# A change to a kernel

A Trainium2 kernel in raw Bass. Each change is traced through the code before it is run; then its result is given, and at the end why.

## The inputs

From the reference program:

~~~python
D_MODEL = 1024
BATCH = 1
SEQ = 512
DEPTH = 1
CTX_LEN = 256
GRID_W = 64
NORM_EPS = 1e-6
RW_HEAD = 64
RW_HEADS = D_MODEL // RW_HEAD
RW_DIM = RW_HEADS * RW_HEAD
RW_DECAY_LORA = 64
RW_AAA_LORA = 64
RW_GATE_LORA = 128
RW_GN_EPS = 64e-5
RW_COLS = 3 * RW_DIM + 2 * RW_DECAY_LORA + 2 * RW_AAA_LORA + RW_GATE_LORA
RW_SPLITS = (RW_DIM, 2 * RW_DIM, 3 * RW_DIM, 3 * RW_DIM + 2 * RW_DECAY_LORA, 3 * RW_DIM + 2 * RW_DECAY_LORA + 2 * RW_AAA_LORA)
SSM_DIM = 2 * D_MODEL
SSM_HEAD = 64
SSM_HEADS = SSM_DIM // SSM_HEAD
SSM_GROUPS = 4
SSM_HPG = SSM_HEADS // SSM_GROUPS
SSM_STATE = 128
SSM_CONV = 5
SSM_CHUNK = 128
SSM_BC = SSM_GROUPS * SSM_STATE
SSM_CONV_DIM = SSM_DIM + 2 * SSM_BC
SSM_COLS = SSM_DIM + SSM_CONV_DIM + 2 * SSM_HEADS
GATE_COLS = 2 * D_MODEL
N_IN = RW_COLS + SSM_COLS + GATE_COLS
IN_SPLITS = (RW_COLS, RW_COLS + SSM_COLS)
N_EXPERTS = 16
EXPERT_FF = 1024
EC_CAPACITY = 2
F32 = jnp.float32
DEPTH_2 = 2
N_MIXERS = 2
N_HGRN_LAYERS = DEPTH_2 // 2
def setup_inputs(seed=0):
    out = dict(first_inputs(seed))
    for name, value in second_inputs(seed + 1).items():
        if name != "x":
            out[name + "_2"] = value
    return out
def setup_inputs(seed=0):
    import zlib
    import numpy as np
    out = dict(_drawn_inputs(seed))
    spreads = {}
    factors = {'norm2_post': 8.0,
     'rw_w2': 3.039,
     'rw_a0': 3.124,
     'rw_ln_w': 6.165,
     'rw_ln_b': 5.531,
     'ssm_conv_b': 2.825,
     'ssm_d': 4.442,
     'ssm_norm': 4.393,
     'ctx_2': 3.279,
     'norm1_g_2': 4.995,
     'norm2_g_2': 2.816,
     'attn_q_gain_2': 8.0,
     'attn_k_gain_2': 8.0,
     'attn_sink_2': 8.0,
     'hgrn_o_gain_2': 8.0,
     'hgrn_lb_logits_2': 6.599,
     'ffn_conv_b_2': 8.0}
    for name, (base, spread) in spreads.items():
        noise = np.random.default_rng([zlib.crc32(name.encode()), seed]).standard_normal(out[name].shape)
        drawn = base * np.exp(spread * noise) if base else spread * noise
        out[name] = jnp.asarray(drawn.astype(out[name].dtype))
    for name, factor in factors.items():
        out[name] = (out[name] * factor).astype(out[name].dtype)
    return out
~~~

## The kernel

This version passes the check below. Parts that the changes do not touch are left out, as marked.

~~~python
from contextlib import ExitStack
import numpy as np
import concourse.bass as bass
from concourse import mybir
F32 = mybir.dt.float32
F32R = mybir.dt.float32r
ALU = mybir.AluOpType
ACT = mybir.ActivationFunctionType
AX = mybir.AxisListType.X
P = 128
BANK = 512
class Stage(ExitStack):
# ... lines 13 to 29 left out
CH = 128
# ... lines 31 to 34 left out
def rwkv(nc, pt, loras, params, edges, consts, ya):
# ... lines 36 to 40 left out
    with Stage(nc) as ctx:
        def sb(n, shape, dt=F32):
            return ctx.enter_context(nc.sbuf_tensor(f"rw_{n}", shape, dt))
# ... lines 44 to 52 left out
        ident, blockones, centre = sb("ident", [P, CH]), sb("blockones", [P, CH]), sb("centre", [P, CH])
# ... lines 54 to 67 left out
        st, sf = sb("st", [P, 5, 2, CH]), sb("sf", [P, 2, CH])
# ... lines 69 to 71 left out
        big = ctx.enter_context(nc.psum_tensor("rw_big", [P, 8, BANK], F32))
# ... lines 73 to 101 left out
        const_in, edge_in, raw_in, par_in = sem("const_in"), sem("edge_in"), sem("raw_in"), sem("par_in")
        cleared, edge_shifted, edge_done, shifted, centre_done, bonus_done = (sem(n) for n in ("cleared", "edge_shifted", "edge_done", "shifted", "centre_done", "bonus_done"))
        sq_done, piece_ready, piece_done = (sem(n) for n in ("sq_done", "piece_ready", "piece_done"))
        rstd_done, run_ready, decays_done, ops_ready = (sem(n) for n in ("rstd_done", "run_ready", "decays_done", "ops_ready"))
        g_ready, g_masked, tr_ready, tr_copied, eye_done = (sem(n) for n in ("g_ready", "g_masked", "tr_ready", "tr_copied", "eye_done"))
        t_ready, t_copied, xx_ready, x_updated = (sem(n) for n in ("t_ready", "t_copied", "xx_ready", "x_updated"))
        pv_ready, pv_copied, wu_ready, wu_copied, post_ready, post_done = (sem(n) for n in ("pv_ready", "pv_copied", "wu_ready", "wu_copied", "post_ready", "post_done"))
        hop_ready, hop_done, y_ready, ys_done, cent_ready, yq_done = (sem(n) for n in ("hop_ready", "hop_done", "y_ready", "ys_done", "cent_ready", "yq_done"))
        var_ready, yr_done, cent_used, bg_ready, out_done, stored = (sem(n) for n in ("var_ready", "yr_done", "cent_used", "bg_ready", "out_done", "stored"))
# ... lines 111 to 118 left out
        with nc.Block() as block:
# ... lines 120 to 494 left out
            def _(pe):
# ... lines 496 to 524 left out
                def outputs(i):
                    pe.wait_ge(hop_done, 4 * i + 4)
                    for c in range(4):
                        for d in range(2):
                            n = ORDER[d].index(c)
                            last = pe.matmul(big[:, Y, c * CH:(c + 1) * CH], st[:, n - 1, d], ar[:, d, c, 1], start=False, stop=c == 3 and d == 1)
                    last.then_inc(y_ready, 1)
# ... lines 532 to 557 left out
                def products(i, c):
                    for d in range(2):
                        if c:
                            pe.wait_ge(g_masked, 24 * i + 4 * c - 2 + 2 * d)
                        width = 2 * CH if c < 4 else CH
# ... lines 563 to 720 left out
def ssm(nc, pt, dt_bias, a_log, d_skip, params, consts, u_out):
    with Stage(nc) as ctx:
        def sb(n, shape, dt=F32):
            return ctx.enter_context(nc.sbuf_tensor(f"ss_{n}", shape, dt))
# ... lines 725 to 727 left out
        ident, tri, ones, one = sb("ident", [P, CH]), sb("tri", [P, 2, CH]), sb("ones", [P, CH]), sb("one", [P, 1])
# ... lines 729 to 743 left out
        big = ctx.enter_context(nc.psum_tensor("ss_big", [P, 8, 512], F32))
# ... lines 745 to 752 left out
        S = {n: sem(n) for n in names}
        def heads(ap):
            return ap.rearrange("p (h n) -> p h n", n=64)
        def kind(k, c, d, g):
            return kinds[:, k, c, d, GH * g:GH * g + GH].unsqueeze(2).to_broadcast([P, GH, 64])
# ... lines 758 to 762 left out
        def tiles(g, pair):
# ... lines 764 to 770 left out
        with nc.Block() as block:
            @block.sync
            def _(sp):
# ... lines 774 to 783 left out
                for dst, src in ((bias[:], dt_bias), (alog[:], a_log), (ident[:], consts["ident"]), (tri[:], consts["tri"]), (ones[:], consts["ones"]),
                                 (skip[:], d_skip), (par[:].rearrange("p (g t) n -> p g t n", g=NG), params.rearrange("g p t n -> p g t n"))):
                    sp.dma_start(dst, src).then_inc(S["const_in"], 16)
# ... lines 787 to 790 left out
                for g in range(NG):
# ... lines 792 to 794 left out
                    sp.dma_start(u_out[g * 4:g * 4 + 4].rearrange("a p t -> p a t"), ez[:]).then_inc(S["stored"], 16)
                    if g + 1 < NG:
                        load_z(g + 1)
                sp.wait_ge(S["stored"], 16 * NG)
            @block.vector
            def _(dve):
# ... lines 801 to 808 left out
                def silu(g, pair):
                    dve.wait_ge(S["sig_done"], 3 * g + pair + 1)
                    dve.tensor_tensor(tiles(g, pair), tiles(g, pair), ex_tiles(pair), ALU.mult).then_inc(S["silu_done"], 1)
# ... lines 812 to 814 left out
                dve.wait_ge(S["const_in"], 112)
# ... lines 816 to 846 left out
                for g in range(NG):
                    more = g + 1 < NG
                    for s, (n, d) in enumerate(steps):
# ... lines 850 to 860 left out
                        if n >= 2:
# ... lines 862 to 865 left out
                            dve.tensor_tensor(heads(tmp[:, m % 2]), heads(big[:, INTER, :]), kind(ECUM, c, d, g), ALU.mult).then_inc(S["tmp_done"], 1)
# ... lines 867 to 891 left out
            def _(act):
# ... lines 893 to 901 left out
                def gate(g, pair):
# ... lines 903 to 905 left out
                    act.activation(ex_tiles(pair), tiles(g, pair), ACT.Sigmoid).then_inc(S["sig_done"], 1)
# ... lines 907 to 917 left out
                def y_copy(g, k):
                    c = (2, 1, 3, 0)[k]
                    act.wait_ge(S["tmp_used"], 8 * g + 4 + k + 1)
                    act.copy(ys[:, c], big[:, c, :]).then_inc(S["ys_copied"], 1)
# ... lines 922 to 944 left out
                for g in range(NG):
# ... lines 946 to 974 left out
                    if g:
                        act.wait_ge(S["stored"], 16 * g)
# ... lines 977 to 983 left out
            def _(pool):
                pool.wait_ge(S["kinds_done"], 2)
                for g in range(NG):
                    tok = lambda c: heads(xtok[:, g % 2, 512 * c:512 * c + 512])
                    pool.wait_ge(S["tr_copied"], TURNS * g + 6)
                    for s, (n, d) in enumerate(steps):
                        c = ORDER[d][n]
                        if n < 5:
# ... lines 992 to 994 left out
                            pool.tensor_tensor(heads(xw[:, i % 2]), tok(c), kind(WJ, c, d, g), ALU.mult).then_inc(S["xw_done"], 1)
                        if s < 4:
                            if 4 * g + s >= 2:
                                pool.wait_ge(S["skip_done"], 4 * g + s - 1)
                            pool.tensor_tensor(heads(xs[:, s % 2]), tok(s), skip[:, GH * g:GH * g + GH].unsqueeze(2).to_broadcast([P, GH, 64]), ALU.mult).then_inc(S["xs_done"], 1)
                        if s == 3:
                            pool.wait_ge(S["tr_copied"], TURNS * g + 7)
                        if n >= 2:
# ... lines 1003 to 1005 left out
                            pool.tensor_tensor(heads(xdt[:, m % 2]), tok(c), kind(DT, c, d, g), ALU.mult).then_inc(S["xdt_done"], 1)
                            for half in range(2):
                                b = 2 * m + half
                                pool.wait_ge(S["exp_done"], b + 1)
                                pool.tensor_tensor(seg[:, b % 4], seg[:, b % 4], cbt[:, g % 2, c].unsqueeze(1).to_broadcast([P, 4, CH]), ALU.mult).then_inc(S["g_done"], 1)
            @block.tensor
            def _(pe):
# ... lines 1013 to 1043 left out
                pe.wait_ge(S["const_in"], 112)
# ... lines 1045 to 1059 left out
                for g in range(NG):
                    more = g + 1 < NG
                    pe.wait_ge(S["tr_copied"], TURNS * g + TURNS)
                    for s, (n, d) in enumerate(steps):
# ... lines 1064 to 1070 left out
                        if s in (2, 3):
                            if g and s == 2:
                                pe.wait_ge(S["out_done"], g)
                            for t in (2 * s - 4, 2 * s - 3):
                                pe.wait_ge(S["xs_done"], 4 * g + t + 1)
                                pe.matmul(big[:, t, :], ident[:], xs[:, t % 2], start=True, stop=False).then_inc(S["skip_done"], 1)
# ... lines 1077 to 1079 left out
                        if n >= 2:
# ... lines 1081 to 1101 left out
                            pe.matmul(big[:, c, :], ident[:], tmp[:, m % 2], start=False, stop=j >= 4).then_inc(S["tmp_used"], 1)
# ... lines 1103 to 1132 left out
N_EXP, CAP = 16, 64
def kept_at(nc):
    return -(-nc.sbuf_base // 32) * 32
def moe(nc, ht, router, w1, w3, w2, consts, out):
    KH = KD // 2
    PAIRS = N_EXP // 2
    with Stage(nc) as ctx:
        def sb(n, shape, dt=F32):
            return ctx.enter_context(nc.sbuf_tensor(f"ex_{n}", shape, dt))
# ... lines 1142 to 1150 left out
        wr, ident = sb("wr", [P, KD, N_EXP]), sb("ident", [P, P])
        pick, slots, slot_of = sb("pick", [N_EXP, PAIRS, P]), sb("slots", [P, CAP]), sb("slot_of", [P, 1])
# ... lines 1153 to 1163 left out
        big = ctx.enter_context(nc.psum_tensor("ex_big", [P, 8, 512], F32))
        S = {n: ctx.sem(f"ro_{n}") for n in (
            "loaded logits maxed exped aff_done rows_ready slots_done cols_ready hot_done ht_ready ht_copied ht_split xe_ready xe_copied sel_ready sel_done").split()}
# ... lines 1167 to 1171 left out
        stored = sem("stored")
# ... lines 1173 to 1179 left out
        with nc.Block() as block:
            @block.sync
            def _(sp):
                sp.dma_start(ident[:], consts["ident"]).then_inc(S["loaded"], 16)
# ... lines 1184 to 1200 left out
            def _(pe):
# ... lines 1202 to 1290 left out
                pe.wait_ge(back_done, KD * (PAIRS - 1))
                pe.wait_ge(S["sel_done"], PAIRS)
# ... lines 1293 to 1295 left out
            def _(act):
                for n in range(8):
                    act.wait_ge(S["ht_ready"], n + 1)
                    act.copy(htok_hi[:, n // 2, (n % 2) * 512:(n % 2) * 512 + 512], big[:, 2 + n % 6, :]).then_inc(S["ht_copied"], 1)
                act.wait_ge(S["maxed"], 1)
                act.activation(aff[:], aff[:], ACT.Exp).then_inc(S["exped"], 1)
                def gathered(n):
                    half, k = n // KD, n % KD
                    act.wait_ge(S["xe_ready"], n + 1)
                    act.copy(xe[:, k, half * 512:half * 512 + 512], big[:, gather_bank(n), :]).then_inc(S["xe_copied"], 1)
                for n in range(KD):
                    gathered(n)
                for e in range(N_EXP):
# ... lines 1309 to 1319 left out
                    for half in range(2):
                        act.copy(ye[64 * par:64 * par + 64, pair % 2, half * 512:half * 512 + 512], big[64 * half:64 * half + 64, 6 + par, :]).then_inc(ye_done, 1)
            @block.vector
            def _(dve):
# ... lines 1324 to 1333 left out
                dve.drain().then_inc(S["maxed"], 1)
                dve.wait_ge(S["exped"], 1)
                dve.tensor_reduce(mx[:], aff[:], AX, ALU.add)
                dve.drain()
                dve.reciprocal(mx[:], mx[:])
                dve.drain()
                dve.tensor_tensor(aff[:], aff[:], mx[:].unsqueeze(2).to_broadcast([P, 4, N_EXP]), ALU.mult)
# ... lines 1341 to 1359 left out
                for half in range(2):
                    for t in range(4):
                        dve.tensor_tensor(onehot[:, half, t].rearrange("p (e c) -> p e c", c=CAP), slot_t[:, t, 8 * half:8 * half + 8].unsqueeze(2).to_broadcast([P, 8, CAP]),
                                                 slots[:].unsqueeze(1).to_broadcast([P, 8, CAP]), ALU.is_equal).then_inc(S["hot_done"], 1)
# ... lines 1364 to 1397 left out
                add_back(N_EXP, PAIRS - 1, range(KD))
            @block.gpsimd
            def _(pool):
                for d in range(0, KD, 2):
                    pool.wait_ge(back_done, KD * (PAIRS - 1) + d + 2)
                    pool.dma_start(out[d * P:(d + 2) * P, :].rearrange("(k p) t -> p k t", p=P), res[:, d:d + 2]).then_inc(stored, 16)
                pool.wait_ge(stored, 16 * KD // 2)
HQ, HD = 16, 64
ATT_SCALE = HD ** -0.5
def attention(nc, qkv, sinks, gains, consts, o_out):
    GROUPS, BLOCKS = 4, 6
    PLAN = [("pair", n) for n in range(3)] + [("sums_q", 0), ("sums_k", 0)] + [("pair", n) for n in range(3, 7)] + [("turn", 0)] + [("pair", n) for n in range(7, 12)]
    slots = [("sums_q", 0, 0), ("sums_k", 0, 0), ("turn", 0, 0)]
    for grp in range(GROUPS):
        for kind, n in PLAN:
            if kind == "pair":
                slots.append((kind, grp, n))
            elif grp + 1 < GROUPS:
                slots.append((kind, grp + 1, 0))
    PAIRS = 12
    N_PAIRS = GROUPS * PAIRS
    with Stage(nc) as ctx:
        def sb(n, shape, dt=F32):
            return ctx.enter_context(nc.sbuf_tensor(f"at_{n}", shape, dt))
        ident, blockones, turn = sb("ident", [P, CH]), sb("blockones", [P, CH]), sb("turn", [P, CH])
        cos, sin, mask = sb("cos", [P, LAT]), sb("sin", [P, LAT]), sb("mask", [P, 3 * CH])
        ident_r, mask_r = sb("ident_r", [P, CH], F32R), sb("mask_r", [P, 3 * CH], F32R)
        sink, nsink, gain, eps = sb("sink", [P, HQ]), sb("nsink", [P, HQ]), sb("gain", [P, 2]), sb("eps", [P, 1])
        x = sb("x", [P, 2, 3, TOK])
        v = sb("v", [HD, 2, TOK])
        sq, rstd = sb("sq", [P, 3, TOK]), sb("rstd", [P, 3, TOK])
# ... lines 1429 to 1441 stand in the diff
            return n // BLOCKS, n % BLOCKS
        def index(s):
            return slots[s][1] * PAIRS + slots[s][2]
        def kind(s):
            return slots[s][0] if 0 <= s < len(slots) else None
        def window(b):
            lo, hi = max(0, b - 1), min(3, b + 1)
            return (lo, hi) if b < 4 else (0, -1)
        def local(b):
            lo, hi = window(b)
            return (hi - lo + 1) * CH
        def width(b):
            return local(b) + 256
        def keys(b):
            lo, hi = window(b)
            return list(range(lo, hi + 1)) + [4, 5]
        def turns(b):
            tiles = 2 * len(keys(b))
            return [range(k, min(k + 4, tiles)) for k in range(0, tiles, 4)]
# ... lines 1461 to 1469 left out
        def scores_of(s):
            w = width(pair_of(s)[1])
            return region(s, 0, 2 * max(w, 512)).rearrange("p (h w) -> p h w", h=2)[:, :, 0:w]
        def probs(s):
            w = width(pair_of(s)[1])
            return p[:, index(s) % 3, 0:2 * w].rearrange("p (h w) -> p h w", h=2)
        def stat(s, a, b):
            return st[:, index(s) % 4, a:b]
        STEPS = range(-2, len(slots) + 1)
        with nc.Block() as block:
            @block.sync
            def _(sp):
                def load(g):
                    if g >= 2:
                        sp.wait_ge(S["scores"], PAIRS * (g - 1))
# ... lines 1485 to 1489 left out
                for dst, src in ((blockones[:], consts["blockones"]), (ident[:], consts["ident"]), (gain[:], gains), (turn[:], consts["turn"])):
                    sp.dma_start(dst, src).then_inc(S["first_in"], 16)
                for dst, src in ((cos[:], consts["cos"]), (sin[:], consts["sin"]), (mask[:], consts["window"]), (sink[:], sinks)):
                    sp.dma_start(dst, src).then_inc(S["const_in"], 16)
                load(1)
                for g in range(GROUPS):
                    if g + 2 < GROUPS:
                        load(g + 2)
                    sp.wait_ge(S["o_copied"], PAIRS * (g + 1))
                    sp.dma_start(o_out[g * 256:(g + 1) * 256, :].rearrange("(a p) t -> p a t", p=P), o[:, g % 2]).then_inc(S[f"stored{g % 2}"], 16)
                for half in range(2):
                    sp.wait_ge(S[f"stored{half}"], 8 * GROUPS)
            @block.vector
            def _(dve):
                def consts_prepared():
                    dve.wait_ge(S["first_in"], 64)
                    dve.wait_ge(S["const_in"], 64)
                    dve.tensor_copy(ident_r[:], ident[:])
                    dve.tensor_copy(mask_r[:], mask[:])
                    dve.tensor_scalar(nsink[:], sink[:], -1.0, None, ALU.mult)
                    dve.drain().then_inc(S["consts_done"], 1)
                def normalize(g):
                    dve.wait_ge(S["rstd_done"], g + 1)
                    for k in range(3):
                        dve.scalar_tensor_tensor(x[:, g % 2, k], x[:, g % 2, k], gain[:, k // 2:k // 2 + 1], rstd[:, k], ALU.mult, ALU.mult)
                    dve.drain().then_inc(S["normed"], 1)
                def rope(s):
                    g = slots[s][1]
                    dve.wait_ge(S["turn_ready"], g + 1)
                    turned = region(s, 0, 1536).rearrange("p (k n) -> p k n", k=3)
                    dve.tensor_tensor(sq[:, :, 0:LAT], turned, sin[:].unsqueeze(1).to_broadcast([P, 3, LAT]), ALU.mult)
                    dve.drain()
                    dve.wait_ge(S["cos_done"], g + 1)
                    dve.tensor_tensor(x[:, g % 2, :, 0:LAT], rstd[:, :, 0:LAT], sq[:, :, 0:LAT], ALU.add)
                    dve.drain().then_inc(S["roped"], 1)
                def maxima(s):
                    h0 = 4 * slots[s][1] + 2 * pair_of(s)[0]
                    dve.wait_ge(S["scores"], index(s) + 1)
                    dve.tensor_reduce(stat(s, 0, 2), scores_of(s), AX, ALU.max)
                    dve.drain()
                    dve.scalar_tensor_tensor(stat(s, 2, 4), stat(s, 0, 2), -ATT_SCALE, nsink[:, h0:h0 + 2], ALU.mult, ALU.min)
                    dve.drain()
                    dve.tensor_tensor(stat(s, 4, 6), stat(s, 2, 4), sink[:, h0:h0 + 2], ALU.add)
                    dve.drain().then_inc(S["maxed"], 1)
                def denominators(s):
# ... lines 1535 to 1542 stand in the diff
                    n = index(s)
                    tiles = turns(pair_of(s)[1])[k]
                    dve.wait_ge(S["pt_ready"], turned_until[n] + k + 1)
# ... lines 1546 to 1563 stand in the diff
                        normalize(slots[s][1])
            @block.scalar
            def _(act):
                def square(g):
                    act.wait_ge(S[f"head_in{g % 2}"], 64 * (g // 2 + 1))
                    if g:
                        act.wait_ge(S["roped"], g)
                    act.activation(sq[:], x[:, g % 2], ACT.Square)
                    act.drain().then_inc(S["squares"], 1)
                def logs(s):
                    k, g, _ = slots[s]
                    if k == "sums_q":
                        act.wait_ge(S["sums_ready"], 2 * g + 1)
                        act.activation(rstd[:, 0:2], region(s, 0, 1536).rearrange("p (k n) -> p k n", k=2), ACT.Ln, scale=1.0 / HD, bias=eps[:]).then_inc(S["rstd_logs"], 1)
                        return
                    act.wait_ge(S["sums_ready"], 2 * g + 2)
                    act.activation(rstd[:, 2], region(s, 0, TOK), ACT.Ln, scale=1.0 / HD, bias=eps[:])
                    act.copy(vt[:, g % 2].rearrange("p c n -> p (c n)"), region(s, 1024, 1408)).then_inc(S["vt_copied"], 1)
                    act.drain()
                    act.activation(rstd[:], rstd[:], ACT.Exp, scale=-0.5)
                    act.drain().then_inc(S["rstd_done"], 1)
                def exponentials(s):
                    n = index(s)
                    act.wait_ge(S["maxed"], n + 1)
                    if n >= 3:
                        act.wait_ge(S["pt_ready"], turned_until[n - 2])
                    for h in range(2):
                        act.activation(probs(s)[:, h], scores_of(s)[:, h], ACT.Exp, scale=ATT_SCALE, bias=stat(s, 2 + h, 3 + h), accum_out=stat(s, 8 + h, 9 + h))
                    act.activation(stat(s, 6, 8), stat(s, 4, 6), ACT.Exp)
                    act.drain().then_inc(S["exped"], 1)
                def copy_turned(s):
                    n = index(s)
# ... lines 1596 to 1609 stand in the diff
                    if kind(s) == "pair" and len(turns(pair_of(s)[1])) > 1:
                        copy_turned(s)
                    if kind(s + 2) == "pair":
                        exponentials(s + 2)
                        if slots[s + 2][2] == 1 and slots[s + 2][1] + 1 < GROUPS:
                            square(slots[s + 2][1] + 1)
# ... lines 1616 to 1636 stand in the diff
                        cosines(slots[s][1])
            @block.tensor
            def _(pe):
                def set_free(s):
                    if s < 0:
                        return
                    k, g, _ = slots[s]
                    if k == "pair":
                        pe.wait_ge(S["exped"], index(s) + 1)
                    elif k == "sums_q":
                        pe.wait_ge(S["rstd_logs"], g + 1)
                    elif k == "sums_k":
                        pe.wait_ge(S["vt_copied"], g + 1)
                    else:
                        pe.wait_ge(S["roped"], g + 1)
                def sums(s):
                    k, g, _ = slots[s]
                    if k == "sums_q":
                        pe.wait_ge(S["squares"], g + 1)
                        for n, a, b, at in ((0, 0, 512, 0), (0, 512, TOK, 512), (1, 0, 256, TOK), (1, 256, TOK, 1024)):
                            last = pe.matmul(region(s, at, at + b - a), blockones[:], sq[:, n, a:b], start=True, stop=True)
                    else:
                        for a, b in ((0, 512), (512, TOK)):
                            pe.matmul(region(s, a, b), blockones[:], sq[:, 2, a:b], start=True, stop=True)
                        for c in range(6):
                            last = pe.transpose(region(s, 1024 + c * HD, 1024 + (c + 1) * HD), v[:, g % 2, c * CH:(c + 1) * CH], ident[0:HD, 0:HD])
                    last.then_inc(S["sums_ready"], 1)
                def quarter_turn(s):
                    g = slots[s][1]
                    pe.wait_ge(S["normed"], g + 1)
                    for k in range(3):
                        last = pe.matmul(region(s, 512 * k, 512 * k + 512), turn[:], x[:, g % 2, k, 0:LAT], start=True, stop=True)
                    last.then_inc(S["turn_ready"], 1)
                def scores(s):
                    g = slots[s][1]
                    a, b = pair_of(s)
                    w, lw, lo = width(b), local(b), window(b)[0]
                    pe.wait_ge(S["roped"], g + 1)
                    pe.wait_ge(S["consts_done"], 1)
# ... lines 1676 to 1680 left out
                    if w > 512:
                        product(0, lw + CH, w, LAT + CH, True).then_inc(S["shared_done"], 1)
                    if lw:
# ... lines 1684 to 1687 left out
                        if w > 512:
                            pe.wait_ge(S["shared_done"], sum(1 for n in range(index(s) + 1) if width(n % BLOCKS) > 512))
                        product(1, 0, lw, lo * CH, False)
                    if w > 512:
                        product(0, lw, lw + CH, LAT, True)
                        last = product(1, lw, w, LAT, True)
                    else:
                        product(0, lw, w, LAT, True)
                        last = product(1, lw, w, LAT, True)
                    last.then_inc(S["scores"], 1)
                def produce(s):
                    k = kind(s)
                    if k is None:
                        return
                    set_free(s - 2)
                    if k == "pair":
                        scores(s)
                    elif k == "turn":
                        quarter_turn(s)
                    else:
                        sums(s)
                def turned(s, k):
# ... lines 1710 to 1716 stand in the diff
                        if by_act:
                            pe.wait_ge(S["pt_copied_act"], by_act)
                    for q, tile in enumerate(tiles):
                        last = pe.transpose(big[:, T_BANK, q * CH:(q + 1) * CH], p[:, n % 3, tile * CH:(tile + 1) * CH], ident[:])
                    last.then_inc(S["pt_ready"], 1)
                def values(s, first):
                    n = index(s)
                    g, b = n // PAIRS, pair_of(s)[1]
                    tiles = keys(b)
                    cut = (len(tiles) + 1) // 2
                    if first:
                        by_dve, by_act = copies_until(n + 1, 0)
                        pe.wait_ge(S["pt_copied"], by_dve)
# ... lines 1730 to 1736 stand in the diff
                                             start=(k == 0), stop=(k == len(tiles) - 1))
                    if not first:
                        last.then_inc(S["pv_ready"], 1)
                pe.wait_ge(S["first_in"], 64)
                for s in STEPS:
                    groups = len(turns(pair_of(s)[1])) if kind(s) == "pair" else 0
                    if groups:
                        turned(s, 0)
                    produce(s + 2)
                    if groups > 1:
                        turned(s, 1)
                    if kind(s - 1) == "pair":
                        values(s - 1, True)
                    if groups > 2:
                        turned(s, 2)
                    if kind(s - 1) == "pair":
                        values(s - 1, False)
# ... lines 1754 to 1757 left out
class WeightUnits:
    def __init__(self, ctx, name, units, slots, size):
        nc = ctx.nc
        self.units, self.slots = units, slots
        self.w_hi = [ctx.enter_context(nc.sbuf_tensor(f"{name}_w_hi{s}", [P, size], F32R)) for s in range(slots)]
        self.w_raw, self.w_lo = zip(*(raw_and_low(ctx, f"{name}_w{s}", [P, size]) for s in range(slots)))
        self.loaded = [ctx.sem(f"{name}_w_loaded{s}") for s in range(slots)]
        self.hi_done, self.ready, self.used = (ctx.sem(f"{name}_{n}") for n in ("w_hi_done", "w_ready", "w_used"))
    def view(self, tiles, u):
        k, n = self.units[u].shape[1:]
        return tiles[u % self.slots][:, 0:k * n].rearrange("p (k n) -> p k n", k=k)
    def load(self, sp, u):
        if u < len(self.units):
            if u >= self.slots:
                sp.wait_ge(self.used, u - self.slots + 1)
            sp.dma_start(self.view(self.w_raw, u), self.units[u]).then_inc(self.loaded[u % self.slots], 16)
    def hi_part(self, act, u):
        if u < len(self.units):
            act.wait_ge(self.loaded[u % self.slots], 16 * (u // self.slots) + 16)
            act.copy(self.view(self.w_hi, u), self.view(self.w_raw, u)).then_inc(self.hi_done, 1)
# ... lines 1778 to 1781 left out
    def products(self, pe, u, acc, x_hi, x_lo, spans, k0=0, first=True, last=True, x_ready=None):
        pe.wait_ge(self.ready, u + 1)
        w_hi, w_lo = self.view(self.w_hi, u), self.view(self.w_lo, u)
        tiles = w_hi.shape[1]
        for k in range(tiles):
            if x_ready is not None:
                pe.wait_ge(x_ready, k0 + k + 1)
            for part, xs in ((w_hi, x_hi), (w_hi, x_lo), (w_lo, x_hi)):
                for a, b in spans:
                    op = pe.matmul(acc[:, a:b], part[:, k], xs[:, k0 + k, a:b], start=(first and k == 0 and part is w_hi and xs is x_hi),
                                   stop=(last and k == tiles - 1 and part is w_lo))
        op.then_inc(self.used, 1)
        return op
def ffn_chain(nc, name, tokens, o_in, w_o, x_in, up, conv, down, x_out, gate_mod, first, second, tail=()):
# ... lines 1796 to 1810 left out
    with Stage(nc) as ctx:
        def sb(n, shape, dt=F32):
            return ctx.enter_context(nc.sbuf_tensor(f"{name}_{n}", shape, dt))
# ... lines 1814 to 1837 left out
        rstd_done = [sem("o_rstd"), sem("d_rstd")]
        scaled = [sem("h_scaled"), sem("t_scaled")]
# ... lines 1840 to 1850 left out
        with nc.Block() as block:
# ... lines 1852 to 1908 left out
            def _(act):
# ... lines 1910 to 1916 left out
                def norm(p, f):
# ... lines 1918 to 1920 left out
                    act.activation(rstd[:], rstd[:], ACT.Exp, scale=-0.5).then_inc(rstd_done[p], 1)
                    for k in range(KD):
                        act.wait_ge(scaled[p], k + 1)
# ... lines 1924 to 1927 left out
                        act.copy(x_hi[:, k], sq[k % 3]).then_inc(shifted[p], 1)
                w.hi_part(act, 0)
                for c in range(4):
                    act.wait_ge(in_loaded[c], 16)
                    k = slice(2 * c, 2 * c + 2)
                    act.copy(x_hi[:, k], o_raw[:, k]).then_inc(in_hi, 1)
# ... lines 1934 to 1954 left out
                for k in range(FT):
                    act.wait_ge(value_done, k + 1)
                    act.copy(a_buf[:, k], ff[:, k]).then_inc(ff_hi, 1)
# ... lines 1958 to 1964 left out
                for j, (dst, g, toks) in enumerate(outs):
                    w.hi_part(act, H0 + j + 2)
                    if j % 2 == 0:
# ... lines 1968 to 1970 left out
                        act.copy(ff[:, j % 8, 0:toks], acc[(D0 + KD + j) % 3][:, 0:toks]).then_inc(t_out[0], 1)
            @block.vector
            def _(dve):
# ... lines 1974 to 1983 left out
                def norm(p):
                    dve.wait_ge(rstd_done[p], 1)
                    for k in range(KD):
                        if k >= 3:
                            dve.drain()
                        dve.tensor_tensor(sq[k % 3], x[:, k], rstd[:], ALU.mult).then_inc(scaled[p], 1)
# ... lines 1990 to 2008 left out
                    dve.scalar_tensor_tensor(fac[:, 1, s], mod[:, 0, first["scale"]:first["scale"] + KD, s], 1.0, gains[:, 0], ALU.add, ALU.mult)
                    dve.tensor_copy(fac[:, 2, s], mod[:, 0, GATE2:GATE2 + KD, s])
                    if to_tail:
                        dve.scalar_tensor_tensor(fac[:, 3, s], mod[:, 1, second["scale"]:second["scale"] + KD, s], 1.0, gains[:, 1], ALU.add, ALU.mult)
# ... lines 2013 to 2071 left out
class RowNorm:
    def __init__(self, ctx, name, count, sq, rstd, sums, ones, eps, on_pe=False):
        self.count, self.sq, self.rstd, self.sums, self.ones, self.eps, self.on_pe = count, sq, rstd, sums, ones, eps, on_pe
        self.taken = ctx.sem(f"{name}_sq_taken")
# ... lines 2076 to 2080 left out
    def square(self, act, k, src):
        if k == self.count - 1:
            act.preload_act_table_set("natural_log")
        if k >= 3:
            act.wait_ge(self.taken if self.on_pe else self.added, k - 2)
# ... lines 2086 to 2091 left out
    def total(self, pe, spans):
        if self.on_pe:
            for k in range(self.count):
# ... lines 2095 to 2097 left out
                last.then_inc(self.taken if k < self.count - 1 else self.summed, 1)
# ... lines 2099 to 2106 left out
    def root(self, act, n):
# ... lines 2108 to 2110 left out
        act.activation(self.rstd, self.rstd, ACT.Exp, scale=-0.5).then_inc(self.rooted, 1)
def merge_chain(nc, name, ya, w_a, yb, b_gain, w_b, gates, w_out, x_in, x_out, h, mods, post, gain, ones_in):
# ... lines 2113 to 2119 left out
    with Stage(nc) as ctx:
        def sb(n, shape, dt=F32):
            return ctx.enter_context(nc.sbuf_tensor(f"{name}_{n}", shape, dt))
# ... lines 2123 to 2147 left out
        consts_done, a_hi_done, a_ready, ga_done, gb_done = (sem(n) for n in ("consts_done", "a_hi_done", "a_ready", "ga_done", "gb_done"))
        a_taken, b_taken, b_scaled, b_hi_done, b_ready = (sem(n) for n in ("a_taken", "b_taken", "b_scaled", "b_hi_done", "b_ready"))
        m_hi_done, m_ready, o_taken, x_done, h_scaled, x_stored = (sem(n) for n in (
            "m_hi_done", "m_ready", "o_taken", "x_done", "h_scaled", "x_stored"))
        ml = b_raw[:, KD:KB]
        with nc.Block() as block:
# ... lines 2154 to 2175 left out
            def _(pe):
# ... lines 2177 to 2190 left out
                for c in range(KD):
                    if c >= 3:
                        pe.wait_ge(o_taken, c - 2)
# ... lines 2194 to 2197 left out
            def _(act):
                def b_part(k):
                    act.wait_ge(b_scaled, k + 1)
                    act.activation(b_hi[:, k], b_raw[:, k], ACT.Identity, scale=b_gains[:, k:k + 1]).then_inc(b_hi_done, 1)
                w.hi_part(act, 0)
                for c in range(4):
                    act.wait_ge(a_in[c], 16)
                    k = slice(2 * c, 2 * c + 2)
                    act.copy(a_hi[:, k], a_raw[:, k]).then_inc(a_hi_done, 1)
# ... lines 2207 to 2210 left out
                act.wait_ge(consts_done, 1)
# ... lines 2212 to 2223 left out
                for c in range(KD):
# ... lines 2225 to 2228 left out
                    if c:
                        act.wait_ge(b_taken, c)
                        act.copy(m_hi[:, c - 1], m_raw[:, c - 1]).then_inc(m_hi_done, 1)
                act.wait_ge(b_taken, KD)
                act.copy(m_hi[:, KD - 1], m_raw[:, KD - 1]).then_inc(m_hi_done, 1)
                for c in range(KD):
                    w.hi_part(act, W0 + c + 2)
                    act.wait_ge(o_taken, c + 1)
# ... lines 2237 to 2246 left out
            def _(dve):
# ... lines 2248 to 2267 left out
                dve.drain().then_inc(consts_done, 1)
# ... lines 2269 to 2298 left out
                for c in range(KD):
                    w.lo_part(dve, W0 + c + 2)
                    dve.wait_ge(w.used, W0 + c + 1)
                    dve.tensor_copy(ml[:, c], acc[(KB + c) % 3][:]).then_inc(o_taken, 1)
# ... lines 2303 to 2322 left out
class ModulationRows:
# ... lines 2324 to 2326 left out
        sb = lambda n, shape: ctx.enter_context(nc.sbuf_tensor(f"{name}_{n}", shape, F32))
# ... lines 2328 to 2334 left out
    def load_vectors(self, sp):
        sp.dma_start(self.vec[:], self.cond_rows.unsqueeze(0).to_broadcast([P, 3, D])).then_inc(self.vec_in, 16)
# ... lines 2337 to 2356 left out
def norm_chain(nc, name, tokens, x_in, x_out, mods, kinds, gain, shift, scale, ones_in, tail, post=None, rows=None):
# ... lines 2358 to 2363 left out
    with Stage(nc) as ctx:
        def sb(n, shape, dt=F32):
            return ctx.enter_context(nc.sbuf_tensor(f"{name}_{n}", shape, dt))
# ... lines 2367 to 2382 left out
        loaded, consts_done, x_done, scaled, shifted, h_ready, out_free = (sem(n) for n in (
# ... lines 2384 to 2408 left out
        with nc.Block() as block:
# ... lines 2410 to 2455 left out
            def evict(eng, copy, j):
# ... lines 2457 to 2460 left out
                copy(stage[:, j % 8, 0:toks], acc[j % 3][:, 0:toks]).then_inc(t_out[evictor(j)], 1)
# ... lines 2462 to 2564 left out
def hgrn(nc, hp, lb_logits, gain, consts, out):
    LEVELS = 7
    ORDER = ((4, 5, 0, 1, 2, 3), (5, 4, 3, 2, 1, 0))
    with Stage(nc) as ctx:
        def sb(n, shape, dt=F32):
            return ctx.enter_context(nc.sbuf_tensor(f"hg_{n}", shape, dt))
        def sem(n):
            return ctx.sem(f"hg_{n}")
        ident, ones = sb("ident", [P, CH]), sb("ones", [P, CH])
# ... lines 2574 to 2588 left out
        big = ctx.enter_context(nc.psum_tensor("hg_big", [P, 8, BANK], F32))
# ... lines 2590 to 2592 left out
        logits_in, ident_in, span_in, const_in = (sem(n) for n in ("logits_in", "ident_in", "span_in", "const_in"))
# ... lines 2594 to 2599 left out
        o_ready, o_copied, sum_ready, rstd_done, out_done, stored = (sem(n) for n in ("o_ready", "o_copied", "sum_ready", "rstd_done", "out_done", "stored"))
        FILLS, PAIRS = 12, 8
# ... lines 2602 to 2619 left out
        with nc.Block() as block:
# ... lines 2621 to 2657 left out
            def _(act):
# ... lines 2659 to 2693 left out
                def squares(i):
# ... lines 2695 to 2835 left out
            def _(pe):
# ... lines 2837 to 2921 left out
                def outputs(i):
                    pe.wait_ge(st_done, 5 * i + 5)
                    pe.wait_ge(sel_done, PAIRS * i + PAIRS)
                    for c in range(4):
                        dst = big[:, Y, c * CH:(c + 1) * CH]
                        for d in range(2):
                            pe.matmul(dst, state[:, d, ORDER[d].index(c)], qd[:, d, c], start=d == 0, stop=False)
                        last = pe.matmul(dst, vt[:, c], a[:, c], start=False, stop=True)
                    last.then_inc(o_ready, 1)
# ... lines 2931 to 2962 left out
def modulation(nc, name, w, cond, consts, out, groups):
    QUARTERS, COLS = 4, 4
    SLOTS = 2
    with Stage(nc) as ctx:
        sb = lambda n, shape: ctx.enter_context(nc.sbuf_tensor(f"{name}_{n}", shape, F32))
        sem = lambda n: ctx.sem(f"{name}_{n}")
        w_slot = [sb(f"w{s}", [P, KD, BANK]) for s in range(SLOTS)]
        x, ident, fold = sb("x", [P, KD, 2]), sb("ident", [P, P]), sb("fold", [P, 2])
# ... lines 2971 to 2976 left out
        x_loaded, x_ready, acc_ready, sums_ready, turned_ready, res_done, stored = (sem(n) for n in (
# ... lines 2978 to 3040 left out
def shape_constants():
# ... lines 3042 to 3068 left out
    inv=(np.float32(10000.0)**(-np.arange(16,dtype=f)/np.float32(16))).astype(f)
# ... lines 3070 to 3092 left out
def program(nc, a, out):
# ... lines 3094 to 3097 left out
    def tiles(t, tokens, cols=4):
# ... lines 3099 to 3138 left out
    def tiled(w, width=512):
# ... lines 3140 to 3206 left out
~~~

## The check

Each version is built for the chip and then run in the instruction-level simulator with its race detector on. The run must end, and the outputs must be finite and agree with the reference within bounds. A version can fail by a data race, a semaphore race, a deadlock, NaN or inf, wrong values, a read of memory that it has not written, or a refusal by the build. The simulator fills memory that was never written with NaN and refuses most reads of bytes that still belong to an earlier tile. The race detector takes semaphore waits and drains, with what follows from them, as order. Queue order serves between TensorE's matmuls and transposes, except in the row-tile case below; on another engine it does not order a compute instruction's write after an earlier compute instruction's read, whatever the distance. It also counts as data races, when nothing orders them, two engines on one PSUM bank and 32-partition quadrant, reads included; two matmuls from different row tiles of one tiling mode into one bank and quadrant; and two Pool instructions in which different Q7 cores both read or both write the same 16 partitions, the cores being counted from each operand's start partition. A wait on an engine's compute instruction covers its earlier compute instructions. Most reads of SBUF or PSUM bytes last written under another tensor's name are refused, padding included.

## Change 1, to the kernel above

~~~diff
--- before.py
+++ after.py
@@ -1429,13 +1429,15 @@
         vt = sb("vt", [P, 2, 6, HD])
         p = sb("p", [P, 3, 1280])
         pt_s = sb("pt", [P, 2, 1280])
-        st = sb("st", [P, 4, 12])
+        st = sb("st", [P, 4, 10])
+        inv = sb("inv", [P, 3, 2, HD])
+        o_t = sb("o_t", [P, 2, 2, CH])
         o = sb("o", [P, 2, 2, TOK])
         big = ctx.enter_context(nc.psum_tensor("at_big", [P, 8, 512], F32))
         flat = big[:].rearrange("p b n -> p (b n)")
         T_BANK, O_BANK = 6, 7
         S = {n: ctx.sem(f"at_{n}") for n in (
-            "first_in const_in eps_done head_in0 head_in1 consts_done squares sums_ready rstd_logs rstd_done vt_copied normed turn_ready cos_done roped shared_done scores maxed exped den_done scaled "
+            "first_in const_in eps_done head_in0 head_in1 consts_done squares sums_ready rstd_logs rstd_done vt_copied normed turn_ready cos_done roped shared_done scores maxed exped den_done o_taken "
             "pt_ready pt_copied pt_copied_act pv_ready o_copied stored0 stored1").split()}
         def pair_of(s):
             _, grp, n = slots[s]
@@ -1535,8 +1537,17 @@
                     dve.wait_ge(S["exped"], index(s) + 1)
                     dve.tensor_tensor(stat(s, 0, 2), stat(s, 8, 10), stat(s, 6, 8), ALU.add)
                     dve.drain()
-                    dve.reciprocal(stat(s, 10, 12), stat(s, 0, 2))
-                    dve.drain().then_inc(S["den_done"], 1)
+                    if index(s) >= 3:
+                        dve.wait_ge(S["pv_ready"], index(s) - 2)
+                    dve.reciprocal(inv[:, index(s) % 3], stat(s, 0, 2).unsqueeze(2).to_broadcast([P, 2, HD])).then_inc(S["den_done"], 1)
+                def outputs(s):
+                    n = index(s)
+                    a, b = pair_of(s)
+                    g = n // PAIRS
+                    dve.wait_ge(S["o_taken"], n + 1)
+                    if g >= 2 and n % PAIRS == 0:
+                        dve.wait_ge(S[f"stored{g % 2}"], 16 * (g // 2))
+                    dve.tensor_tensor(o[:, g % 2, a, b * CH:(b + 1) * CH], o_t[:, n % 2, 0], o_t[:, n % 2, 1], ALU.mult).then_inc(S["o_copied"], 1)
                 def copy_turned(s, k):
                     if k == 1:
                         return
@@ -1546,18 +1557,20 @@
                     dve.tensor_copy(pt_s[:, n % 2, tiles[0] * CH:(tiles[-1] + 1) * CH], big[:, T_BANK, 0:len(tiles) * CH]).then_inc(S["pt_copied"], 1)
                 dve.memset(eps[:], 1e-6).then_inc(S["eps_done"], 1)
                 consts_prepared()
-                for s in STEPS:
+                for s in range(-2, len(slots) + 2):
                     groups = len(turns(pair_of(s)[1])) if kind(s) == "pair" else 0
                     if groups:
                         copy_turned(s, 0)
-                    if kind(s + 1) == "pair":
-                        denominators(s + 1)
+                    if kind(s - 2) == "pair":
+                        outputs(s - 2)
                     if kind(s + 2) == "pair":
                         maxima(s + 2)
                     elif kind(s + 2) == "turn":
                         rope(s + 2)
                     for k in range(1, groups):
                         copy_turned(s, k)
+                    if kind(s) == "pair":
+                        denominators(s)
                     if kind(s + 2) == "sums_k" and slots[s + 2][1] == 0:
                         normalize(0)
                     if kind(s) == "sums_k" and slots[s][1]:
@@ -1596,14 +1609,12 @@
                     tiles = turns(pair_of(s)[1])[1]
                     act.wait_ge(S["pt_ready"], turned_until[n] + 2)
                     act.copy(pt_s[:, n % 2, tiles[0] * CH:(tiles[-1] + 1) * CH], big[:, T_BANK, 0:len(tiles) * CH]).then_inc(S["pt_copied_act"], 1)
-                def outputs(s):
+                def taken(s):
                     n = index(s)
-                    a, b = pair_of(s)
-                    g = n // PAIRS
                     act.wait_ge(S["pv_ready"], n + 1)
-                    if g >= 2 and n % PAIRS == 0:
-                        act.wait_ge(S[f"stored{g % 2}"], 16 * (g // 2))
-                    act.copy(o[:, g % 2, a, b * CH:(b + 1) * CH], big[:, O_BANK, 0:CH]).then_inc(S["o_copied"], 1)
+                    if n >= 2:
+                        act.wait_ge(S["o_copied"], n - 1)
+                    act.copy(o_t[:, n % 2].rearrange("p h q -> p (h q)"), big[:, O_BANK, 0:2 * CH]).then_inc(S["o_taken"], 1)
                 act.wait_ge(S["eps_done"], 1)
                 square(0)
                 for s in STEPS:
@@ -1616,21 +1627,14 @@
                     elif kind(s + 2) in ("sums_q", "sums_k"):
                         logs(s + 2)
                     if kind(s - 1) == "pair":
-                        outputs(s - 1)
+                        taken(s - 1)
             @block.gpsimd
             def _(pool):
                 def cosines(g):
                     pool.wait_ge(S["normed"], g + 1)
                     pool.wait_ge(S["consts_done"], 1)
                     pool.tensor_tensor(rstd[:, :, 0:LAT], x[:, g % 2, :, 0:LAT], cos[:].unsqueeze(1).to_broadcast([P, 3, LAT]), ALU.mult).then_inc(S["cos_done"], 1)
-                def scale(s):
-                    w = width(pair_of(s)[1])
-                    pool.wait_ge(S["den_done"], index(s) + 1)
-                    for h in range(2):
-                        pool.tensor_tensor(probs(s)[:, h], probs(s)[:, h], stat(s, 10 + h, 11 + h).to_broadcast([P, w]), ALU.mult).then_inc(S["scaled"], 1)
                 for s in STEPS:
-                    if kind(s + 1) == "pair":
-                        scale(s + 1)
                     if kind(s + 2) == "sums_k" and slots[s + 2][1] == 0:
                         cosines(0)
                     if kind(s) == "sums_k" and slots[s][1]:
@@ -1710,7 +1714,7 @@
                     n = index(s)
                     b = pair_of(s)[1]
                     tiles = turns(b)[k]
-                    pe.wait_ge(S["scaled"], 2 * n + 1 + tiles[-1] // len(keys(b)))
+                    pe.wait_ge(S["exped"], n + 1)
                     if turned_until[n] + k:
                         by_dve, by_act = copies_until(n, k)
                         pe.wait_ge(S["pt_copied"], by_dve)
@@ -1730,7 +1734,9 @@
                         pe.wait_ge(S["pt_copied_act"], by_act)
                         pe.wait_ge(S["vt_copied"], g + 1)
                         if n:
-                            pe.wait_ge(S["o_copied"], n)
+                            pe.wait_ge(S["o_taken"], n)
+                        pe.wait_ge(S["den_done"], n + 1)
+                        pe.transpose(big[:, O_BANK, CH:2 * CH], inv[:, n % 3].rearrange("p h d -> p (h d)"), ident[:])
                     for k in range(*((0, cut) if first else (cut, len(tiles)))):
                         for h in range(2):
                             last = pe.matmul(big[64 * h:64 * h + 64, O_BANK, 0:CH], vt[:, g % 2, tiles[k]], pt_s[:, n % 2, (h * len(tiles) + k) * CH:(h * len(tiles) + k + 1) * CH],
~~~

### Trace

1. The hunks in order.
- Allocations: `st` shrinks to 10 columns; new `inv` [P,3,2,64] and `o_t` [P,2,2,128]; semaphore `scaled` becomes `o_taken`.
- DVE `denominators`: the reciprocal goes, broadcast, into `inv[:, n % 3]` after a `pv_ready` wait. A new DVE `outputs` multiplies the halves of `o_t` into `o` (`o_taken`, `stored`, `o_copied`).
- DVE loop: one more trip; `outputs(s - 2)` added; `denominators` moves from s+1 to s, after the copies.
- ACT: `outputs` becomes `taken`, copying bank 7 columns 0:256 into `o_t[:, n % 2]`.
- Pool: `scale` is removed, with its `den_done` wait and the `scaled` increments.
- PE `turned`: waits on `exped` instead of `scaled`.
- PE `values`: waits on `o_taken` and `den_done`, then transposes `inv` into bank 7 columns 128:256.

2. Legality and space. SBUF grows by 1536 + 2048 bytes per partition less 32; the total cannot be formed from the printed lines. The transpose is fp32 [128,128] into fp32 PSUM, 512 bytes inside bank 7. ACT reads PSUM, and DVE reads two SBUF operands from partition 0. A stride-0 broadcast input on DVE addresses only a free dimension. The highest `stat` column is now 9, inside 10. Each new operand sits in a memory its engine may use.

3. Values. `inv[q, h, d]` = 1/den[q,h]. Transposed, partition 64h+d, column q holds 1/den[q,h]. The value matmuls put head h on partitions 64h..64h+63, column q, so the product matches elementwise. Unnormalised probabilities are at most 1, because the bias is min(-scale·max, -sink). The layout agrees.

4. Written-bits in bank 7. The transpose is issued before the k=0 matmuls. Those carry `start=(k == 0)`, which the Trainium skill, page "PSUM — Partial Sum Buffer", says clears bits over bank and quadrant but leaves data. Columns 128:256 survive, and no transpose falls inside an open group, since it runs only under `if first:`. Accumulation is intact. The transpose contracts over 128 rows like the value matmuls, so no second row tile is involved.

5. Bank 7 between engines. The transpose of pair n follows `pe.wait_ge(S["o_taken"], n)`, the copy of pair n-1. ACT's copy follows `pv_ready >= n + 1`, raised by the last matmul, issued after the transpose. DVE no longer needs bank 7. Both directions have a wait.

6. `inv` and `o_t`. `inv` slot n%3 is written for n = 0, 1, 2 without waiting. For n=3 the wait is `pv_ready >= 1`, the end of values(0), which read slot 0. For n=47 it is 45, pair 44, slot 2. The PE read follows `den_done >= n + 1`, attached to the reciprocal. `o_t` slot n%2: `taken(2)` waits for `o_copied >= 1`, outputs(0); `taken(47)` waits for 46, outputs(45). DVE reads after `o_taken >= n + 1`. The `stored` wait moved intact, and SP still waits for 12(g+1). Every first read has its writer ordered ahead.

7. Progress. Slots: 0–2 are set-up, pairs 0–2 sit at 3–5, `sums_q`/`sums_k` at 6–7, pairs 3–6 at 8–11, `turn` at 12, pairs 7–11 at 13–17. The last group has 12 slots; the total is 3+45+12 = 60. Step s on DVE needs `o_taken` of slot s-2, from ACT step s-1, which needs values(s-2) from PE step s-1, which needs `den_done` from DVE step s-2. `denominators(s)` needs `exped` from ACT step s-2 and a `pv_ready` from PE step s-2 or earlier. All dependencies point backwards. The last pair, slot 59, gets `outputs` at s=61, the final value of `range(-2, 62)`. Counts reach 48 with no cycle.

8. `p` reuse. Pool no longer touches `p`. PE reads after `exped >= n + 1`, and `exponentials` for n waits for `pt_ready >= turned_until[n - 2]`, read as all turns of pairs up to n-3; its definition is left out. The removal leaves this ring ordered as before.

9. `st` reuse, four slots, now that `denominators(m)` runs one step later. It reads `stat(0..1)` in the reciprocal, and columns 6–9 in the add. The drain after the reciprocal is gone. Does `maxima(m+4)`, which rewrites columns 0–1 of the same slot, overtake it? `maxima(m+4)` is at step ≥ s+2. At step s+1, `maxima` or `rope` drains, or `denominators(s+1)` drains. For s=5 (pair 2), `maxima(8)` at step 6 drains. For s=11 (pair 6), step 12 has `maxima(14)`. A drain always lies between.

10. ACT writes columns 6–9 in `exponentials(m+4)` after `maxed >= m+5`, raised at DVE step (slot of m+4)-2. With consecutive pairs, m at slot s, that step is s+2, later than `denominators(s)` at step s, and ends in a drain. Example: pair 7 at slot 13, pair 11 at slot 17, `maxima(17)` at step 15. The read is covered.

11. `denominators(m)` writes columns 0–1, earlier read by `maxima(m)`, which drained. It follows `exped >= m + 1`. ACT reads only columns 2–5 there. `maxima(m+4)` overwrites columns 2–5, read by `exponentials(m)`; DVE waited on `exped >= m + 1` at step s, before step s+2. That wait now comes one step later than before, yet still ahead of the write.

12. `o` and `pt_s`. `outputs` writes disjoint blocks of `o`; the store reads after `o_copied`. `pt_s` slot n%2 is rewritten by DVE `copy_turned(s, 0)` after `pt_ready` for pair n. Is values(n-2), its reader, finished? PE issued values(s-2) in step s-1 or earlier, before `turned(s, 0)`, and a wait on an engine's compute instruction covers its earlier compute instructions. ACT's copy has the same cover. `inv` rewrites by DVE of its own earlier write are ordered through `den_done` and `pv_ready`.

13. Semaphores. `o_copied` now has only DVE as incrementer, `o_taken` only ACT, `den_done` only DVE, each by one per pair. No wait can be met by two sources. The removed `scaled` chain told PE that `denominators` was done; PE now gets that from `den_done`. Score regions are still released by `exped` in `set_free`.

14. Weighing. No fault followed from the printed lines. The riskiest new access is the transpose into bank 7 beside the value accumulation; `pe.wait_ge(S["o_taken"], n)` closes it against ACT, and its position before `start=(k == 0)` closes the written-bits question. Remaining uncertainty lies in SBUF space and the broadcast reciprocal at build. The forecast is a pass.

Verdict before the run: it passes the check (chance of passing: 85 in 100).

### Result

The version passed the check. It also gave the right result on a Trainium2 chip.

## Why change 1 passed

A near version failed with a data race:

~~~text
PsumBankConflict: PSUM bank conflict (core 0): Activation READ(at_big) and the earlier PE WRITE(at_big) both use PSUM bank 7, partitions 0-31, and nothing orders them: the earlier instruction is PE instruction #16079 and engine Activation is only synchronized with PE instructions through #16076.
Prior Instruction I-28569 :  PE Matmult out=[dt.float32@at_big_set+3584:[[4096, 64], [1, 128]]] in=[dt.float32@at_pt_set+128:[[2560, 128], [1, 128]], dt.float32@at_vt_set+64:[[768, 128], [1, 64]]] start_tensor_calc=False stop_tensor_calc=False tile_size=(128, 64) tile_position=(0, 0) 
[cut]
~~~

From that version to this one (the hunks that bear on the fault; 4 others are left out):

~~~diff
--- before.py
+++ after.py
@@ -1545,9 +1545,8 @@
                     a, b = pair_of(s)
                     g = n // PAIRS
-                    dve.wait_ge(S["inv_copied"], n + 1)
-                    dve.wait_ge(S["pv_ready"], n + 1)
+                    dve.wait_ge(S["o_taken"], n + 1)
                     if g >= 2 and n % PAIRS == 0:
                         dve.wait_ge(S[f"stored{g % 2}"], 16 * (g // 2))
-                    dve.tensor_tensor(o[:, g % 2, a, b * CH:(b + 1) * CH], big[:, O_BANK, 0:CH], inv_t[:, n % 2], ALU.mult).then_inc(S["o_copied"], 1)
+                    dve.tensor_tensor(o[:, g % 2, a, b * CH:(b + 1) * CH], o_t[:, n % 2, 0], o_t[:, n % 2, 1], ALU.mult).then_inc(S["o_copied"], 1)
                 def copy_turned(s, k):
                     if k == 1:
@@ -1611,10 +1610,10 @@
                     act.wait_ge(S["pt_ready"], turned_until[n] + 2)
                     act.copy(pt_s[:, n % 2, tiles[0] * CH:(tiles[-1] + 1) * CH], big[:, T_BANK, 0:len(tiles) * CH]).then_inc(S["pt_copied_act"], 1)
-                def inverses(s):
+                def taken(s):
                     n = index(s)
-                    act.wait_ge(S["inv_ready"], n + 1)
+                    act.wait_ge(S["pv_ready"], n + 1)
                     if n >= 2:
                         act.wait_ge(S["o_copied"], n - 1)
-                    act.copy(inv_t[:, n % 2], big[:, O_BANK, CH:2 * CH]).then_inc(S["inv_copied"], 1)
+                    act.copy(o_t[:, n % 2].rearrange("p h q -> p (h q)"), big[:, O_BANK, 0:2 * CH]).then_inc(S["o_taken"], 1)
                 act.wait_ge(S["eps_done"], 1)
                 square(0)
@@ -1736,8 +1735,7 @@
                         pe.wait_ge(S["vt_copied"], g + 1)
                         if n:
-                            pe.wait_ge(S["inv_copied"], n)
-                            pe.wait_ge(S["o_copied"], n)
+                            pe.wait_ge(S["o_taken"], n)
                         pe.wait_ge(S["den_done"], n + 1)
-                        pe.transpose(big[:, O_BANK, CH:2 * CH], inv[:, n % 3].rearrange("p h d -> p (h d)"), ident[:]).then_inc(S["inv_ready"], 1)
+                        pe.transpose(big[:, O_BANK, CH:2 * CH], inv[:, n % 3].rearrange("p h d -> p (h d)"), ident[:])
                     for k in range(*((0, cut) if first else (cut, len(tiles)))):
                         for h in range(2):
~~~

The riskiest new access is the read of PSUM bank 7, which now holds both the transposed `inv` (columns 128:256) and the value accumulation (columns 0:128). The deciding rule comes from the Trainium skill, page "PSUM — Partial Sum Buffer": two engines on one bank and 32-partition quadrant collide even at disjoint columns. The message applies the same rule.

The near version shows the failure. Its ScalarE copy of `big[:, O_BANK, CH:2 * CH]` waited on `inv_ready`, raised by the transpose, and not on `pv_ready`. The value matmuls follow the transpose into the same bank. The message names one: it reads `at_pt` and `at_vt` and writes `at_big` at offset 3584 = 7 × 512. ScalarE was synchronized through PE #16076, and the write was #16079. Its `at_pt` offset of 128, its tile position (0, 0) and `start_tensor_calc=False` make it the matmul for k = 1, h = 0, the third after the transpose, which fits #16076 being the transpose.

Here `taken` waits with `act.wait_ge(S["pv_ready"], n + 1)`. The last value matmul raises `pv_ready`, and by the check's rule that wait covers the earlier PE instructions, the transpose included. One copy then takes `big[:, O_BANK, 0:2 * CH]` into `o_t`. In the other direction, `pe.wait_ge(S["o_taken"], n)` holds the next transpose until that copy has finished. VectorE multiplies from SBUF only, so a single engine reads bank 7.

The trace in hindsight. Step 5 decided it, through "ACT's copy follows `pv_ready >= n + 1`", the wait that the near version's ScalarE copy lacked. Step 14 named only the opposite wait, `o_taken`. Step 9 says `maxima(m+4)` comes at "step ≥ s+2" and is right; its example "step 12 has `maxima(14)`" concerns pair 6 at slot 11, where that drain does lie between. One sentence of step 5 is wrong: "DVE no longer needs bank 7" implies an earlier DVE read, but in the printed lines before the change ScalarE's `outputs` read that bank, not VectorE. The other steps hold on recount. Step 8 rested on the left-out `turned_until`, and step 2 could not total SBUF. The build and the chip run settle the SBUF space and the broadcast reciprocal.

To carry over. When a change packs a second TensorE result into a PSUM bank that an accumulation also uses, check that the reader waits on the last TensorE write to that bank, not only on the producer of its own columns, and that the next write waits on the reader.
